# A change to a kernel

A Trainium2 kernel in raw Bass. Each change is traced through the code before it is run; then its result is given, and at the end why.

## The inputs

From the reference program:

~~~python
D_MODEL = 2048
BATCH = 1
SEQ = 256
DEPTH = 2
GRID_W = 64
CTX_LEN = 256
ROPE_THETA = 10000.0
Q_BLOCK = 128
LN_EPS = 1e-6
RMS_EPS = 1e-6
A_HEADS = 8
A_Q_LORA = 768
A_KV_LORA = 512
A_NOPE = 128
A_ROPE = 64
A_V = 128
A_SCALE = (A_NOPE + A_ROPE) ** -0.5
B_HEADS = 8
B_KV_HEADS = 2
B_GROUP = B_HEADS // B_KV_HEADS
B_HEAD_DIM = 128
B_SCALE = B_HEAD_DIM ** -0.5
A_WIDTH = A_HEADS * A_V
B_WIDTH = B_HEADS * B_HEAD_DIM
ATTN_WIDTH = A_WIDTH + B_WIDTH
ATTN_IN = A_Q_LORA + A_KV_LORA + A_ROPE + B_WIDTH + 2 * B_KV_HEADS * B_HEAD_DIM + ATTN_WIDTH
C_EXPAND = 2
C_WIDTH = C_EXPAND * D_MODEL
C_GROUPS = 16
C_GROUP_DIM = C_WIDTH // C_GROUPS
N_EVEN = (DEPTH + 1) // 2
N_ODD = DEPTH // 2
DEEPNORM_ALPHA = (2.0 * DEPTH) ** 0.25
DEEPNORM_BETA = (8.0 * DEPTH) ** -0.25
DEPTH_2 = 1
MIX_WIDTH = D_MODEL
HEAD_DIM = 128
DELTA_WIDTH = MIX_WIDTH // 2
N_DELTA_HEADS = DELTA_WIDTH // HEAD_DIM
DILATED_WIDTH = MIX_WIDTH - DELTA_WIDTH
N_BRANCH = 3
ATTN_BLOCK = 128
def setup_inputs(seed=0):
    out = dict(first_inputs(seed))
    for name, value in second_inputs(seed + 1).items():
        if name != "x":
            out[name + "_2"] = value
    return out
def setup_inputs(seed=0):
    import zlib
    import numpy as np
    out = dict(_drawn_inputs(seed))
    spreads = {}
    factors = {'ctx': 8.0,
     'c_ctx': 4.612,
     'ada_b': 8.0,
     'w_in_attn': 2.682,
     'wq_b': 8.0,
     'q_lora_norm': 8.0,
     'kv_lora_norm': 8.0,
     'wkv_b': 3.773,
     'q_norm_b': 8.0,
     'k_norm_b': 8.0,
     'norm_mix_w_2': 3.936,
     'delta_norm_w_2': 6.729,
     'norm_ffn_w_2': 11.956,
     'norm_final_w_2': 7.927}
    for name, (base, spread) in spreads.items():
        noise = np.random.default_rng([zlib.crc32(name.encode()), seed]).standard_normal(out[name].shape)
        drawn = base * np.exp(spread * noise) if base else spread * noise
        out[name] = __import__('jax').numpy.asarray(drawn.astype(out[name].dtype))
    for name, factor in factors.items():
        out[name] = (out[name] * factor).astype(out[name].dtype)
    return out
~~~

## The kernel

This version passes the check below. Parts that the changes do not touch are left out, as marked.

~~~python
from contextlib import ExitStack
import itertools
import math
import numpy as np
import concourse.bass as bass
from concourse import mybir
F32 = mybir.dt.float32
F32R = mybir.dt.float32r
I32 = mybir.dt.int32
ALU = mybir.AluOpType
ACT = mybir.ActivationFunctionType
AX = mybir.AxisListType
D = 2048
KT = 16
T = 256
UNIT = 2048
SLOTS = 4
HIGH = 3
A_SCALE = (128 + 64) ** -0.5
B_SCALE = 128 ** -0.5
SLAB = 53100
KEEP = 9360
ALPHA = 4.0 ** 0.25
# ... lines 24 to 41 left out
    cols, at, n = {}, [], 0
# ... lines 43 to 49 left out
    return cols, np.ascontiguousarray(np.concatenate(at, axis=1))
def constants():
# ... lines 52 to 67 left out
    base = [("ident", eye), ("ones", np.ones((128, 128))), ("mean", np.full((128, 128), 1.0 / D)),
# ... lines 69 to 80 left out
    up = (p[:, None] <= p[None, :]).astype(np.float32)
# ... lines 82 to 101 left out
class Linear:
    def __init__(self, name, w, kts, segs, outs, split, rows=0):
# ... lines 104 to 108 left out
        self.groups, used = [], 512
        for i, (m, cols) in enumerate(outs):
            if used + cols > 512:
                self.groups.append([])
                used = 0
            self.groups[-1].append((i, m, used, cols))
            used += cols
        self.us = []
def plan():
# ... lines 118 to 147 left out
        for x, base in (("q", 4128), ("k", 4128 + 3072), ("v", 4128 + 6144)):
# ... lines 149 to 171 left out
    for name, n in order:
        L = lin[name]
# ... lines 174 to 178 left out
LIN, UNITS, HEAD = plan()
# ... lines 180 to 185 left out
    for u, (L, k0, k1) in enumerate(UNITS):
# ... lines 187 to 192 left out
def pack_later(inputs):
    w = np.asarray(inputs["ada_w"])
    out = np.empty((len(LATER), 4, 128, 2048), np.float32)
    for n, (layer, blk) in enumerate(LATER):
# ... lines 197 to 199 left out
def pack_columns(inputs):
    return np.ascontiguousarray(np.concatenate(
        [np.asarray(inputs[src], np.float32).reshape(n, 128).T for _, src, n in COLUMNS], axis=1))
def plan_later():
    steps, ends = {}, {}
    first, n = LIN["ckv"].us[0], 0
    wq, oA, fg = LIN[("wq", 0)].us[0], LIN[("oA", 0)].us[0], LIN[("fg", 0, 0)].us[0]
    credit = 0.0
    for u in range(first, len(UNITS)):
# ... lines 209 to 211 left out
        last = LIN[("oA", 3)].us[3]
        while n < 64 and (credit >= 1 or (u == last and n < 48)):
            credit = max(0.0, credit - 1)
            steps.setdefault(u, []).append(n)
            if n % 4 == 3:
                ends.setdefault(min(u + 2, last) if n < 48 else u + 2, []).append(n // 4)
# ... lines 218 to 229 stand in the diff
    def restart(self):
        self.held = {}
    def up(self, sem, *names, by=1):
        self.held[sem] = self.held.get(sem, 0) + by
        for n in names:
            self.value[n] = (sem, self.held[sem])
        return self.handle(sem), by
    def now(self, sem):
        return self.handle(sem), self.held.get(sem, 0)
class Banks:
# ... lines 240 to 244 left out
    def claim(self, ring, name):
        i = self.turn.get(ring, 0)
        self.turn[ring] = i + 1
        b = ring[i % len(ring)]
        before = self.holds.get(b)
        self.holds[b] = name
        self.where[name] = b
        return b, before
# ... lines 253 to 255 left out
class Blank:
    def then_inc(self, sem, n):
        return self
    def wait_ge(self, sem, n):
        return self
    def dma_start(self, *a, **k):
        return self
# ... lines 263 to 266 left out
    def copy(self, *a, **k):
        return self
    def mul(self, *a, **k):
        return self
    def activation(self, *a, **k):
        return self
    def tensor_copy(self, *a, **k):
        return self
    def tensor_tensor(self, *a, **k):
        return self
# ... lines 277 to 292 left out
def program(nc, a, out, cmaps):
    with ExitStack() as ctx:
        made = {}
        def sem(name):
            if name not in made:
                made[name] = ctx.enter_context(nc.semaphore(name))
            return made[name]
        base = -(-nc.sbuf_base // 32) * 32
        ctx.enter_context(nc.sbuf_tensor("slab", [128, SLAB], F32))
        pieces = {}
        def piece(o, n, dt):
            if (o, n, dt) not in pieces:
                name = f"{'r' if dt == F32R else 'f'}_{o}_{n}"
                pieces[(o, n, dt)] = nc.alloc_sbuf_tensor_at(name, [128, n], dt, offset=base + 4 * o)
            return pieces[(o, n, dt)]
# ... lines 308 to 310 left out
        up, now = tally.up, tally.now
        def at(*name):
            if counting[0]:
                return None, 0
            s, v = tally.value[name]
            return sem(s), v
        def ps(*name):
            return psum[banks.where[name]]
        def claim(e, ring, *name):
            b, before = banks.claim(ring, name)
            if before is not None:
                e.wait_ge(*at("out", *before))
# ... lines 323 to 338 left out
            def take(self, *dims):
                return self.place(*dims)[0]
# ... lines 341 to 346 left out
        W = Region(0, UNIT * (SLOTS + HIGH))
        raw = [W.place(UNIT) for _ in range(SLOTS)]
        high = [W.place(UNIT) for _ in range(HIGH)]
        K = Region(W.size, KEEP)
        R = Region(W.size + KEEP, SLAB - KEEP - W.size)
        C = K.const("base")
# ... lines 353 to 358 left out
        def V(name, i=0, n=1):
            return col[:, first_col[name] + i:first_col[name] + i + n]
        cv, cvr = K.take(16, 2), K.place(16, 4)[1]
# ... lines 362 to 364 left out
        end, K.at = K.at, acc_at
        Sst = K.take(8, 128)
        assert K.at <= end
        X = K.take(KT, T)
# ... lines 369 to 371 left out
        cs = K.take(2, T)[0:32, :, :]
        dm = K.take(3, 16)
        ab, alg, dtb = K.take(2, 32), K.take(16), K.take(16)
        gg, bt, tg = K.take(2, 16), K.take(2, 16), K.take(2, 16)
        cum, etot, ecum = K.take(2, 2, 8), K.take(2, 2, 8), K.take(2, 2, 8)
# ... lines 377 to 388 stand in the diff
        qn, qp = qnp[:, 0:8, :], qnp[:, 8:16, :]
        HChi = gate_r
        HCT, HLT = (HChi, HCr), (HLhi, HLr)
        flat_c, flat_l = (v.rearrange("p a b -> p (a b)") for v in (HC, HL))
        kn_ = [v[:, 0:2048].rearrange("p (a b) -> p a b", a=4) for v in (flat_l, flat_c)]
# ... lines 394 to 399 stand in the diff
                    [t2[:, 1024 * i:1024 * i + 1024].rearrange("p (a b) -> p a b", a=4) for i in range(2)])
        probs = [at_place(flat_c[:, 2048:3584], flat_c[:, 0:2048]), at_place(high[0][0][:, 0:1536], high[1][0])]
        R.at = 0
        (Hf, Hlo), Hhi = R.place(KT, T), R.place(KT, T)[1]
        H = (Hhi, Hlo)
# ... lines 405 to 413 left out
        assert R.at <= R.size - UNIT
        R.at = after_H
# ... lines 416 to 425 left out
        R.at = sb_at
        Sb = R.take(3, 768)
        dq, dk, dv = ([R.take(*d) for _ in range(2)] for d in ((6, T), (6, T), (3, 2, 256)))
        mark1, R.at = R.at, mix_at
        Pt, rt = [R.take(6, T)], [R.take(512)]
        assert R.at <= mix_at + 8 * T
        R.at = mark1
# ... lines 433 to 437 left out
        R.at = mark0
# ... lines 439 to 442 left out
        R.at = 0
        gX, gY, gXT, gAT = R.take(4, 512), R.take(4, 512), R.take(4, 512), R.take(4, 512)
        assert R.at == after_H
        R.at = mark1
# ... lines 447 to 449 left out
        R.at = after_H
# ... lines 451 to 457 left out
        v4 = lambda v: v.rearrange("p (a b) -> p a b", a=4)
# ... lines 459 to 461 left out
        def unit_view(buf, u):
            L, k0, k1 = UNITS[u]
            return buf[:, 0:(k1 - k0) * L.width]
        def unit_cut(buf, u):
            L, k0, k1 = UNITS[u]
            return unit_view(buf, u).rearrange("p (k c) -> p k c", k=k1 - k0)
        def first_unit(name):
            return LIN[name].us[0]
        att = [(h, qt) for h in list(range(8, 16)) + list(range(8)) for qt in range(2)]
# ... lines 471 to 480 stand in the diff
                    *up("out_dma", ("out stored",), by=16))
            e.wait_ge(*at("out stored"))
        def mm(e, o, lhsT, rhs, start, stop):
            return e.matmul(o, lhsT, rhs, start=start, stop=stop, skip_group_check=True)
        def pe_unit(e, name, n, held, operands, ready=None):
            L = LIN[name]
            u, k0, k1 = L.us[n], L.cuts[n], L.cuts[n + 1]
            e.wait_ge(*at("lo", u) if L.split else at("landed", u))
            for kt in range(k0, k1):
                for step in (ready(kt) if ready is not None else []):
                    e.wait_ge(*at(*step))
                for q, members in enumerate(L.groups):
                    if kt == 0:
                        held[q] = claim(e, LINS, "lin", name, q)
                    for x, (i, m, off, cols) in enumerate(members):
# ... lines 496 to 508 stand in the diff
                        names.append(("used", u))
                    if names:
                        ins.then_inc(*up("pe_linear", *names))
            for blk in LATER_ENDS.get(u, []):
                pe_later_end(e, blk)
        def pe_linear(e, name, operands, ready=None, side=None, rate=1):
            held = {}
            for n in range(LIN[name].n):
# ... lines 517 to 520 left out
            e.wait_ge(*at("later summed", 4 * n + 3))
            for i in range(4):
                ins = mm(e, o[:, i:i + 1], acc[n % 2][:, i * 128:(i + 1) * 128], ones[:, 0:1], i == 0, True)
            ins.then_inc(*up("pe_ada", ("ps", "later", n)))
        def turn_four(e, o, src, sem_name, *names):
            for j in range(4):
# ... lines 527 to 544 stand in the diff
            for kt in range(4):
                c4r = cvr[:, 4 * n + kt, :]
                mm(e, held[blk][0:4, :], c4r, hi[:, kt, :], n + kt == 0, False)
                ins = mm(e, held[blk][0:2, :], c4r[:, 0:2], lo[:, kt, :], False, n + kt == 6)
            ins.then_inc(*up("pe_linear", ("used", u), *([("ps", "ada", blk)] if n == 3 else [])))
        def pe_ada_turn(e, blk):
            o = claim(e, SIDE, "adaT", blk)
            e.wait_ge(*at("const base"))
            e.wait_ge(*at("out", "ada", blk))
            for i in range(4):
                ins = mm(e, o[:, 2 * i:2 * i + 2], mrow[0:4, i * 128:(i + 1) * 128], C["twice"][0:4, :], i == 0, True)
            ins.then_inc(*up("pe_ada", ("ps", "adaT", blk)))
        def pe_head(e):
            held = {"cq": {}, "qb0": {}, "ckv": {}}
            e.wait_ge(*at("cv split"))
            for s, (name, n) in enumerate(HEAD):
                if name[0] == "ada":
                    pe_ada_unit(e, name[1], n, held)
                elif name == "ckv":
# ... lines 564 to 573 stand in the diff
            o = claim(e, SIDE, "rms", name)
            for i in range(tiles):
                if i % 2 == 0:
                    yield
                e.wait_ge(*at("rms sq", name, i))
                mm(e, o[:, 0:n], ones, tmpA[i % 2][:, 0:n], i == 0, i == tiles - 1).then_inc(
                    *up("pe_norm", ("rms mm", name, i), ("ps", "rms", name)))
        def pe_norms_first(e):
            yield from pe_rms_cols(e, "cq", 6, T)
            yield
            yield
            yield from pe_rms_cols(e, "ckv", 4, 512)
# ... lines 586 to 595 left out
        def pe_apply(e, name, slot, p, hs):
            e.wait_ge(*at("hrs", name))
            o = claim(e, SIDE, "apply", name, p)
            for x, h in enumerate(hs):
# ... lines 600 to 604 left out
        def pe_qk(e):
# ... lines 606 to 609 left out
            for p in range(5):
                if p < 4:
                    pe_apply(e, "qb", 0, p, (2 * p, 2 * p + 1))
                if p > 0:
                    e.wait_ge(*at("applied", "qb", p - 1))
# ... lines 615 to 629 left out
        def pe_attention(e):
            for i in range(NATT + 4):
                if i < NATT:
                    h, qt = att[i]
                    qq = slice(qt * 128, (qt + 1) * 128)
                    if h >= 8:
                        e.wait_ge(*at("roped", ("qb", (h - 8) // 2)))
# ... lines 637 to 766 left out
        def pe_delta(e):
# ... lines 768 to 788 left out
            for dr in range(2):
# ... lines 790 to 817 left out
                for l in range(1, 7):
                    for n in range(4):
                        o = claim(e, ALLB, "Y", dr, l, n)
                        e.wait_ge(*at("L", dr, l, n))
                        e.wait_ge(*at("X", dr, l - 1, n))
# ... lines 823 to 881 left out
        def tensor_program(e):
# ... lines 883 to 962 left out
            for tt in range(2):
                for q in range(4):
                    o = claim(e, SIDE, "fT", tt, q)
                    e.wait_ge(*at("h4", 4 * q + 3))
                    turn_four(e, o, lambda j: Hf[:, 4 * q + j, tt * 128:(tt + 1) * 128], "pe_norm", ("ps", "fT", tt, q))
        ahead_act, ahead_dve = [0], [0]
        def act_hi(e, upto):
# ... lines 970 to 978 stand in the diff
            for n in range(L.n):
                if L.split:
                    act_hi(e, L.us[n] + 2)
                run_on(side, rate[n] if isinstance(rate, list) else rate)
        def act_out(e, name, q, dst, src, *names):
            e.wait_ge(*at("ps", "lin", name, q))
            return e.copy(dst, src(ps("lin", name, q))).then_inc(*up("act_out", ("out", "lin", name, q), *names))
        whole = lambda b: b[:, :]
        pair = lambda b: two(b[:, :])
        def act_const(e, name, view):
            e.dma_start(view["all"], a["const_" + name]).then_inc(*up("const_" + name, ("const " + name,), by=16))
        def act_head(e):
            e.dma_start(col, a["columns"]).then_inc(*up("columns", ("columns",), by=16))
# ... lines 992 to 1038 stand in the diff
            e.activation(rs[:, tt, :], mv[:, tt, 1:2], ACT.Sqrt, bias=eps).then_inc(*up("act_head", ("deviation", tt)))
        def act_normalise(e, tt):
            e.wait_ge(*at("scale", tt))
# ... lines 1042 to 1052 stand in the diff
            e.wait_ge(*at("out", "xh", 3, 3))
            for x in range(4 * q, 4 * q + 4):
                v = HL[:, x, :]
                e.activation(v, v, ACT.Identity, bias=mod[0][:, x, 0:1], scale=mod[0][:, 16 + x, 0:1]).then_inc(*up("act_h"))
            e.wait_ge(*now("act_h"))
            e.copy(HLhi[:, 4 * q:4 * q + 4, :], HL[:, 4 * q:4 * q + 4, :]).then_inc(*up("act_h", ("h hi", q)))
        def act_hc(e, q):
            e.wait_ge(*at("ctx modulated", q))
            e.copy(HChi[:, 4 * q:4 * q + 4, :], HC[:, 4 * q:4 * q + 4, :]).then_inc(*up("act_h", ("hc hi", q)))
        def act_squares(e, kind, name, tiles, tmps, n):
            for i, v in enumerate(tiles):
                if i >= 2:
                    e.wait_ge(*at(kind + " mm", name, i - 2))
                e.activation(tmps[i % 2][:, 0:n], v, ACT.Square).then_inc(*up("act_norm", (kind + " sq", name, i)))
                if i % 2 == 1:
                    yield
        def act_rms_cols(e, name, tiles, n, count):
            yield from act_squares(e, "rms", name, tiles, tmpA, n)
            e.wait_ge(*at("ps", "rms", name))
            if name == "ckv":
                e.wait_ge(*at("rms", "cq", 5))
# ... lines 1074 to 1077 left out
        def act_norms_first(e):
            e.wait_ge(*at("out", "lin", "cq", 2))
            yield from act_rms_cols(e, "cq", [cq[:, i, :] for i in range(6)], T, 768)
            e.wait_ge(*at("out", "lin", "ckv", 3))
# ... lines 1082 to 1087 left out
        def act_qk(e):
# ... lines 1089 to 1093 left out
            e.wait_ge(*at("roped", ("qb", 3)))
# ... lines 1095 to 1098 left out
        def act_attention(e):
            for i in range(NATT + 4):
                if i < NATT:
                    scale = A_SCALE if att[i][0] < 8 else B_SCALE
                    if i == 0:
                        e.wait_ge(*at("used", LIN["kb"].us[1]))
                    if i == 16:
                        e.wait_ge(*at("used", LIN[("gate", 1)].us[3]))
# ... lines 1107 to 1112 left out
                if 0 <= j < NATT:
# ... lines 1114 to 1117 left out
                    e.copy(probs[j // 16][1][(j // 2) % 2][:, :, qt * 128:(qt + 1) * 128], v4(ps("tp", j)[:, :])).then_inc(
                        *up("act_att", ("out", "tp", j)))
                yield
        def act_square_sum(e, name, src, source, tmps, sq, free):
            for q in range(8):
# ... lines 1123 to 1126 left out
                e.activation(two(tmps[q % 2][:, :]), src[:, 2 * q:2 * q + 2, :], ACT.Square).then_inc(*up("act_norm", (name, "sq", q)))
# ... lines 1128 to 1131 left out
        def act_affine(e, name, layer, into):
            for i in range(0, KT, 2):
                e.wait_ge(*at(name, "done", i // 2))
                v = X[:, i, :]
                e.activation(v, v, ACT.Identity, bias=V("ln_b", 16 * layer + i), scale=V("ln_g", 16 * layer + i)).then_inc(
                    *up("act_norm", (into, "in", i)))
        def act_fourier(e, blk):
            half = blk // 4
            for gi in range(2):
# ... lines 1141 to 1143 left out
                e.copy(ac[gi], two(ps("tok", blk, gi)[:, :])).then_inc(*up("act_dft", ("out", "tok", blk, gi)))
            yield
            for gi in range(3):
                if gi < 2:
# ... lines 1148 to 1151 left out
                    e.copy(qs[gi], pq[:, :, 129:T]).then_inc(*up("act_dft", ("q kept", blk, gi)))
                    e.copy(ys[gi][:, :, 0:129:128], pq[:, :, 0:129:128]).then_inc(*up("act_dft", ("ends kept", blk, gi)))
                if gi > 0:
                    i = 4 * (blk % 4) + 2 * (gi - 1)
                    e.wait_ge(*at("fy", blk, gi - 1))
                    e.copy(fyhi[:, i:i + 2, :], fy[:, i:i + 2, :]).then_inc(*up("act_dft", ("fy hi", blk, gi - 1)))
# ... lines 1158 to 1166 left out
        def act_dilated(e, hf):
            for i in range(8):
# ... lines 1169 to 1175 left out
                if 0 <= j < 4:
# ... lines 1177 to 1181 left out
                    e.copy(dst[:, 0:4, qt * 128:(qt + 1) * 128], v4(ps("dt1", hf, j)[:, :])).then_inc(*up("act_dil", ("out", "dt1", hf, j)))
                    e.wait_ge(*at("ps", "dt2", hf, j))
                    e.copy(dst[:, 4:6, qt * 128:(qt + 1) * 128], two(ps("dt2", hf, j)[:, 0:T])).then_inc(
                        *up("act_dil", ("out", "dt2", hf, j)))
                j = i - 4
                if 0 <= j < 4 and j % 2 == 1:
                    hh = j // 2
                    e.wait_ge(*at("ps", "dtv", hf, hh))
                    e.copy(mixed[:, 8 + 2 * hf + hh, :], ps("dtv", hf, hh)[:, 0:T]).then_inc(
                        *up("act_dil", ("out", "dtv", hf, hh), ("mixed", 8 + 2 * hf + hh)))
                yield
        def act_gates(e):
            e.wait_ge(*at("gates landed"))
            e.wait_ge(*at("raw g"))
# ... lines 1196 to 1203 left out
        def act_conv(e):
            for t in range(25):
                if t > 0:
                    e.wait_ge(*at("conv", t - 1))
                    e.activation(qkv[:, t - 1, :], qkv[:, t - 1, :], ACT.Silu).then_inc(*up("act_conv", ("qkv", t - 1)))
                yield
        def act_delta(e):
            for name, slot, g0 in (("dlq", 0, 0), ("dlk", 1, 8)):
                e.wait_ge(*at("qkv", g0 + 7))
# ... lines 1213 to 1218 left out
            for c in range(2):
                for q in range(2):
                    e.wait_ge(*at("ps", "vT", c, q))
                    e.copy(qkv[:, 16 + 4 * q:20 + 4 * q, c * 128:(c + 1) * 128], v4(ps("vT", c, q)[:, :])).then_inc(
# ... lines 1223 to 1262 left out
        def act_ffn(e, b):
# ... lines 1264 to 1267 left out
            e.activation(o0, o0, ACT.Silu).then_inc(*up("act_ffn", ("fsilu", b)))
# ... lines 1269 to 1271 left out
            if half == 1 and b == 11:
                e.wait_ge(*at("used", LIN[("oX", 0, 3)].us[5]))
            e.copy(acthi[:, i:i + 2, :], act[:, i:i + 2, :]).then_inc(*up("act_ffn", ("act hi", b)))
            yield
        def scalar_program(e):
# ... lines 1277 to 1294 left out
            def gate_out(b):
                for q in range(2):
                    i = 4 * b + 2 * q
                    e.wait_ge(*at("ps", "lin", ("gate", b), q))
                    e.activation(gate[:, i:i + 2, :], pair(ps("lin", ("gate", b), q)), ACT.Silu).then_inc(
# ... lines 1300 to 1320 left out
            for q in range(8):
                e.wait_ge(*at("y", 2 * q + 1))
                e.copy(HCr[:, 2 * q:2 * q + 2, :], gate[:, 2 * q:2 * q + 2, :]).then_inc(*up("act_att", ("y hi", q)))
# ... lines 1324 to 1332 left out
            for i in range(KT):
                e.wait_ge(*at("h1 f", i))
                e.copy(Hhi[:, i, :], Hf[:, i, :]).then_inc(*up("act_norm", ("h1 hi", i)))
            side = None
            for half in range(2):
                for b in range(4):
# ... lines 1339 to 1341 left out
                    for q in range(2):
                        i = 4 * b + 2 * q
                        if half == 1 and b + q == 0:
                            e.wait_ge(*at("used", LIN[("oF", 0, 3)].us[3]))
                        e.wait_ge(*at("ps", "lin", ("fg", half, b), q))
                        e.activation(fy[:, i:i + 2, :], pair(ps("lin", ("fg", half, b), q)), ACT.Silu).then_inc(
# ... lines 1348 to 1362 left out
            e.dma_start(pos_i, a["positions_2"][0, :].partition_broadcast(32)).then_inc(*up("positions", ("positions",), by=16))
# ... lines 1364 to 1366 left out
            for i in range(KT):
                e.wait_ge(*at("h2 f", i))
                e.copy(Hhi[:, i, :], Hf[:, i, :]).then_inc(*up("act_norm", ("h2 hi", i)))
# ... lines 1370 to 1400 left out
            for b in range(2):
                act_units(e, ("z", b), conv)
                for q in range(2):
                    i = 4 * b + 2 * q
                    e.wait_ge(*at("ps", "lin", ("z", b), q))
                    e.activation(z[:, i:i + 2, :], pair(ps("lin", ("z", b), q)), ACT.Silu).then_inc(
# ... lines 1407 to 1411 left out
            act_square_sum(e, "rms ffn", X, lambda q: [("x2", 2 * q + 1)], tmpX, sqX, None)
            act_hi(e, first_unit(("ff", 0)) + 2)
            for i in range(KT):
                e.wait_ge(*at("h3 f", i))
                e.copy(Hhi[:, i, :], Hf[:, i, :]).then_inc(*up("act_norm", ("h3 hi", i)))
            side = None
            for half in range(2):
                for b in range(11 * half, 11 * half + 11):
                    act_units(e, ("ff", b), side)
                    for q in range(2):
# ... lines 1422 to 1424 left out
                        act_out(e, ("ff", b), q, cst[n % 4][:, :], whole)
# ... lines 1426 to 1429 left out
            act_square_sum(e, "rms fin", X, lambda q: [("x4", 2 * q + 1)], tmpX, sqX, ("h3 f", 15))
            for tt in range(2):
                for q in range(4):
                    e.wait_ge(*at("ps", "fT", tt, q))
                    e.copy(osb[4 * tt + q], ps("fT", tt, q)[:, :]).then_inc(
                        *up("act_norm", ("out", "fT", tt, q), ("stored row", 4 * tt + q)))
        def dve_lo(e, upto):
# ... lines 1437 to 1444 stand in the diff
                dve_later(e, n)
            for blk in LATER_ENDS.get(u, []):
                dve_later_end(e, blk)
        def dve_units(e, name, side=None, rate=1):
            L = LIN[name]
            for n in range(L.n):
                if L.split:
                    dve_lo(e, L.us[n] + 2)
                dve_after(e, L.us[n])
                run_on(side, rate[n] if isinstance(rate, list) else rate)
        def dve_later(e, n):
            j = (n // 4) % 2
            o = acc[j]
            e.wait_ge(*at("own landed", n))
            for kt in range(4):
                s = cv[:, 4 * (n % 4) + kt, 0:1]
                if n % 4 + kt == 0:
                    e.wait_ge(*(at("ps", "later", n // 4 - 2) if n >= 8 else at("cv")))
# ... lines 1463 to 1467 left out
        def dve_mod_end(e, layer, blk, n, src, *names):
            bias = V("ada_b", 48 * layer + 4 * blk, 4).unsqueeze(2).to_broadcast([128, 4, n])
            m = mod[layer][:, 4 * blk:4 * blk + 4, 0:n]
            e.tensor_tensor(m, src[:, 0:4 * n].rearrange("p (m n) -> p m n", n=n), bias, ALU.add).then_inc(
# ... lines 1472 to 1478 left out
        def dve_moments(e, tt):
            e.wait_ge(*at("x landed", tt))
            for g in range(4):
                e.bn_stats(st[:, tt, g, :], srcs[tt][:, g * 512:(g + 1) * 512]).then_inc(*up("dve_head"))
            e.wait_ge(*now("dve_head"))
            e.bn_aggr(mv[:, tt, :], st[:, tt, :, :]).then_inc(*up("dve_head", ("moments", tt)))
        def dve_scale(e, tt):
            e.wait_ge(*at("deviation", tt))
            e.reciprocal(rs[:, tt, :], rs[:, tt, :]).then_inc(*up("dve_head"))
            e.wait_ge(*now("dve_head"))
            e.scalar_tensor_tensor(nb[:, tt, :], mv[:, tt, 0:1], -1.0, rs[:, tt, :], ALU.mult, ALU.mult).then_inc(
                *up("dve_head", ("scale", tt)))
        def dve_head(e):
# ... lines 1492 to 1513 stand in the diff
            v = slice(4 * q, 4 * q + 4)
            e.tensor_tensor(HLr[:, v, :], HL[:, v, :], HLhi[:, v, :].bitcast(F32), ALU.subtract).then_inc(*up("dve_h", ("h", q)))
        def dve_hc_modulate(e, q):
            e.wait_ge(*at("out", "xh", 1, 3))
            e.wait_ge(*now("dve_mod"))
            for x in range(4 * q, 4 * q + 4):
                v = HC[:, x, :]
                e.tensor_scalar(v, v, mod[0][:, 16 + x, 1:2], mod[0][:, x, 1:2], ALU.mult, ALU.add).then_inc(
                    *up("dve_h", ("ctx modulated", q)))
        def dve_hc(e, q):
            e.wait_ge(*at("hc hi", q))
            v = slice(4 * q, 4 * q + 4)
            e.tensor_tensor(HCr[:, v, :], HC[:, v, :], HChi[:, v, :].bitcast(F32), ALU.subtract).then_inc(*up("dve_h", ("hc", q)))
        def dve_rms_cols(e, name, tiles, n, gain):
# ... lines 1528 to 1533 left out
            for i, v in enumerate(tiles):
                e.scalar_tensor_tensor(v, v, V(gain, i), sqA[:, 0:n], ALU.mult, ALU.mult).then_inc(*up("dve_norm", ("rms", name, i)))
            yield
        def dve_norms_first(e):
            yield from dve_rms_cols(e, "cq", [cq[:, i, :] for i in range(6)], T, "q_lora")
# ... lines 1539 to 1583 left out
        def dve_attention(e):
            for i in range(NATT + 4):
                if i < NATT:
                    scale = A_SCALE if att[i][0] < 8 else B_SCALE
                    e.wait_ge(*at("ps", "sc", i))
                    e.tensor_reduce(mx[:, 0, i:i + 1], ps("sc", i)[:, :], AX.X, ALU.max).then_inc(*up("dve_att"))
# ... lines 1590 to 1606 left out
        def dve_out(e, name, layer, col0, into):
            L = LIN[name]
# ... lines 1609 to 1623 left out
        def dve_layer_norm(e, name, src, dst, sq):
            e.wait_ge(*at("ps", "mean", name))
            for q in range(8):
                e.tensor_tensor(dst[:, 2 * q:2 * q + 2, :], src[:, 2 * q:2 * q + 2, :], rows2(ps("mean", name)[:, 0:T]),
                                ALU.subtract).then_inc(*up("dve_norm", (name, "cen", q), ("out", "mean", name)))
# ... lines 1629 to 1636 left out
        def dve_affine(e, name, layer, into):
            for i in range(1, KT, 2):
                e.wait_ge(*at(name, "done", i // 2))
                v = X[:, i, :]
                e.tensor_scalar(v, v, V("ln_g", 16 * layer + i), V("ln_b", 16 * layer + i), ALU.mult, ALU.add).then_inc(
                    *up("dve_norm", (into, "in", i)))
        def dve_split_H(e, name):
            for i in range(KT):
                e.wait_ge(*at(name + " hi", i))
                e.tensor_tensor(Hlo[:, i, :], Hf[:, i, :], Hhi[:, i, :].bitcast(F32), ALU.subtract).then_inc(*up("dve_norm", (name, i)))
        def dve_rms(e, name, gain, sq, h):
            dve_rstd(e, name, sq)
            for i in range(KT):
                e.scalar_tensor_tensor(Hf[:, i, :], X[:, i, :], V(gain, i), sq[:, 0:T], ALU.mult, ALU.mult).then_inc(
                    *up("dve_norm", (h, i)))
        def dve_fourier(e, blk):
            half = blk // 4
            yield
            for gi in range(3):
                if gi > 0:
                    i = 4 * (blk % 4) + 2 * (gi - 1)
                    e.wait_ge(*at("fy hi", blk, gi - 1))
                    e.tensor_tensor(fylo[:, i:i + 2, :], fy[:, i:i + 2, :], fyhi[:, i:i + 2, :].bitcast(F32), ALU.subtract).then_inc(
                        *up("dve_dft", ("fy split", half, 2 * (blk % 4) + gi - 1)))
                if gi < 2:
# ... lines 1662 to 1664 left out
                    e.tensor_tensor(Y[:, :, 1:128], pq[:, :, 1:128], Q, ALU.subtract).then_inc(*up("dve_dft"))
# ... lines 1666 to 1757 left out
        def dve_taps(e, o, s, tap, width, sem_name, *names):
            r = width // 2
            ins = e.tensor_scalar(o, s, tap(r), None, ALU.mult)
            for j in range(width):
# ... lines 1762 to 1766 left out
                lo, hi = max(0, -d), T - max(0, d)
# ... lines 1768 to 1777 left out
        def dve_delta(e):
# ... lines 1779 to 1792 left out
            for dr in range(2):
# ... lines 1794 to 1828 left out
                for l in range(1, 7):
                    for n in range(4):
# ... lines 1831 to 1835 left out
                        if l < 6:
                            e.tensor_tensor(gX[:, n, :], gX[:, n, :], ps("dX", dr, l, n)[:, :], ALU.subtract).then_inc(
# ... lines 1838 to 1845 left out
                for n, (c, hf) in enumerate(grp):
# ... lines 1847 to 1851 left out
                    if n < 2:
                        e.tensor_tensor(v4(R4), vv, c4(bv), ALU.mult).then_inc(*up("dve_delta", ("rhs", dr, n)))
                    else:
                        e.wait_ge(*at("ps", "kS", dr, n))
                        e.tensor_tensor(v4(R4), v4(ps("kS", dr, n)[:, :]), c4(ecum[:, dr, c, 4 * hf:4 * hf + 4]), ALU.mult).then_inc(
                            *up("dve_delta", ("out", "kS", dr, n)))
                        e.wait_ge(*now("dve_delta"))
                        e.tensor_tensor(v4(R4), vv, v4(R4), ALU.subtract).then_inc(*up("dve_delta"))
                        e.wait_ge(*now("dve_delta"))
                        e.tensor_tensor(v4(R4), v4(R4), c4(bv), ALU.mult).then_inc(*up("dve_delta", ("rhs", dr, n)))
                if dr == 1:
                    for n, (c, hf) in enumerate(grp):
# ... lines 1864 to 1866 left out
                        e.tensor_tensor(dst, v4(ps("o", dr, n)[:, :]), dst, ALU.add).then_inc(*up("dve_delta", ("out", "o", dr, n)))
# ... lines 1868 to 1875 left out
            for q in (4, 5, 6, 7, 0, 1, 2, 3):
                e.wait_ge(*at("mix hi", q))
                e.tensor_tensor(mixlo[:, 2 * q:2 * q + 2, :], mixed[:, 2 * q:2 * q + 2, :], Hhi[:, 2 * q:2 * q + 2, :].bitcast(F32),
                                ALU.subtract).then_inc(*up("dve_delta", ("mix split", q)))
        def dve_ffn(e, b):
# ... lines 1881 to 1890 left out
            if b == 11:
                e.wait_ge(*at("used", LIN[("oX", 0, 3)].us[5]))
# ... lines 1893 to 1896 left out
            e.wait_ge(*at("act hi", b))
            e.tensor_tensor(actlo[:, i:i + 2, :], v, acthi[:, i:i + 2, :].bitcast(F32), ALU.subtract).then_inc(
                *up("dve_ffn", ("act split", half, b % 11)))
            yield
        def vector_program(e):
# ... lines 1902 to 1916 left out
            for p in range(4):
# ... lines 1918 to 1921 left out
                for i in range(2):
                    e.wait_ge(*at("used", LIN[("gate", 1)].us[3]))
# ... lines 1924 to 1931 left out
            for q in range(8):
                e.wait_ge(*at("y hi", q))
                e.tensor_tensor(gate_r[:, 2 * q:2 * q + 2, :], gate[:, 2 * q:2 * q + 2, :], HCr[:, 2 * q:2 * q + 2, :].bitcast(F32),
                                ALU.subtract).then_inc(*up("dve_att", ("y split", q)))
            e.wait_ge(*at("X in"))
# ... lines 1937 to 1950 left out
            e.tensor_scalar(X[:, :, :], X[:, :, :], ALPHA, None, ALU.mult).then_inc(*up("dve_out"))
# ... lines 1952 to 1992 left out
            dve_lo(e, first_unit(("ff", 0)) + 2)
# ... lines 1994 to 2001 left out
                    dve_units(e, ("oX", half, b), side, [1, 1, 1, 1, 1, 1])
                    side = None
                    dve_out(e, ("oX", half, b), None, 0, ("x4",) if half else ("x3",))
            dve_rms(e, "rms fin", "fin", sqX, "h4")
        def gpsimd_program(e):
            for n in range(64):
# ... lines 2008 to 2014 stand in the diff
            for hf in range(4):
                for x, buf in (("q", dq), ("k", dk)):
                    for br in range(3):
                        v = buf[hf % 2][0:32, 2 * br:2 * br + 2, :]
                        e.wait_ge(*at("sine", 1))
# ... lines 2020 to 2027 left out
            for dr in range(2):
                tri, lev = ec["upto" if dr == 0 else "from"], "f" if dr == 0 else "b"
                for m in range(4):
                    G = v4(gG[:, m, :])
                    e.wait_ge(*at("exp G", dr, m))
                    e.tensor_tensor(G, G, b4(tri), ALU.mult).then_inc(*up("pool_delta", ("masked G", dr, m)))
                for l in range(7):
                    for m in range(4):
# ... lines 2036 to 2038 left out
                        e.tensor_tensor(v4(gL[:, m, :]), v4(gAT[:, m, :]), b4(ec[f"{lev}{l}"]), ALU.mult).then_inc(
# ... lines 2040 to 2081 left out
~~~

## The check

Each version is built for the chip and then run in the instruction-level simulator with its race detector on. The run must end, and the outputs must be finite and agree with the reference within bounds. A version can fail by a data race, a semaphore race, a deadlock, NaN or inf, wrong values, a read of memory that it has not written, or a refusal by the build. The simulator fills memory that was never written with NaN and refuses most reads of bytes that still belong to an earlier tile.

## Change 1, to the kernel above

~~~diff
--- before.py
+++ after.py
@@ -218,12 +218,23 @@
             n += 1
     return steps, ends
 LATER_STEPS, LATER_ENDS = plan_later()
-MOMENT_SLOT = {1: 2, 2: 3, 5: 0, 6: 1}
-NORM_SLOT = {5: 2, 6: 3, 9: 0, 10: 1}
-TURN_SLOT = {6: 2, 7: 3, 11: 0, 12: 1}
+RAW_OF = [u % 6 if u < len(HEAD) - 4 else u % SLOTS for u in range(len(UNITS))]
+HIGH_OF = [u % 4 if u < len(HEAD) - 4 else u % HIGH for u in range(len(UNITS))]
+def before(of):
+    last, out = {}, []
+    for u, b in enumerate(of):
+        out.append(last.get(b))
+        last[b] = u
+    return out
+RAW_BEFORE, HIGH_BEFORE = before(RAW_OF), before(HIGH_OF)
+MOMENT_SLOT = {2: 2, 3: 3, 6: 0, 7: 1}
+NORM_SLOT = {5: 2, 7: 3, 10: 0, 11: 1}
+TURN_SLOT = {3: ("xT", 2, 0), 4: ("xT", 2, 2), 5: ("xT", 3, 0), 6: ("xT", 3, 2), 7: ("xh", 2, 0), 8: ("xh", 2, 2),
+             9: ("xh", 3, 0), 10: ("xh", 3, 2), 12: ("xh", 0, 0), 13: ("xh", 0, 2), 14: ("xh", 1, 0), 15: ("xh", 1, 2)}
 ADA_SLOT = {s + 1: name[1] for s, (name, n) in enumerate(HEAD) if name[0] == "ada" and n == 3}
 LAST_BLOCK = dict(zip((4, 1, 5, 2, 6, 3, 7), (0, 4, 1, 5, 2, 6, 3)))
-LAT_SLOT = {s: blk - 4 for s, blk in ADA_SLOT.items() if blk >= 4}
+H_SLOT = {12: 0, 17: 1, 28: 2, 39: 3}
+CTX_SLOT = {20: 0, 23: 1, 32: 2, 41: 3}
 class Tally:
     def __init__(self, handle):
         self.handle, self.held, self.value = handle, {}, {}
@@ -377,12 +388,14 @@
         (HC, HCr), (HL, HLr) = R.place(KT, T), R.place(KT, T)
         mark = R.at
         xt, ct = R.take(2, D), R.take(2, D)
-        mrow = R.take(512)
         R.at = (R.size - UNIT) // 8 * 8
+        raw.append((piece(R.base + R.at, UNIT, F32), piece(R.base + R.at, UNIT, F32R)))
         own = R.take(4, 512)
         R.at = mark
         gate, gate_r = R.place(KT, T)
         cq, ckv, kpe = R.take(6, T), R.take(4, 512), R.take(512)
+        high.append((piece(R.base + R.at, UNIT, F32), piece(R.base + R.at, UNIT, F32R)))
+        raw.insert(4, (piece(R.base + R.at + UNIT, UNIT, F32), piece(R.base + R.at + UNIT, UNIT, F32R)))
         qb, kb, vb = R.take(8, T), R.take(2, 512), R.take(4, T)
         fc = R.const("first")
         qnp, HLhi = R.place(KT, T)
@@ -394,6 +407,7 @@
         va_ = [v[:, 2048:4096].rearrange("p (a b) -> p a b", a=4) for v in (flat_l, flat_c)]
         tmpA = [R.take(512) for _ in range(2)]
         sqA = R.take(512)
+        mrow = tmpA[0]
         assert R.at <= R.size - UNIT
         def at_place(p3, t2):
             return (p3.rearrange("p (a b) -> p a b", a=3),
@@ -471,10 +485,10 @@
         NATT = len(att)
         def sync_program(e):
             for u, (L, k0, k1) in enumerate(UNITS):
-                if u >= SLOTS:
-                    e.wait_ge(*at("used", u - SLOTS))
+                if RAW_BEFORE[u] is not None:
+                    e.wait_ge(*at("used", RAW_BEFORE[u]))
                 src = a["units"][OFFSETS[u]:OFFSETS[u + 1]].rearrange("(p c) -> p c", p=128)
-                e.dma_start(unit_view(raw[u % SLOTS][0], u), src).then_inc(*up(f"w_slot{u % SLOTS}", ("landed", u), by=16))
+                e.dma_start(unit_view(raw[RAW_OF[u]][0], u), src).then_inc(*up(f"w_slot{RAW_OF[u]}", ("landed", u), by=16))
             for i in range(8):
                 e.wait_ge(*at("stored row", i))
                 e.dma_start(out[0, (i // 4) * 128:(i // 4 + 1) * 128, (i % 4) * 512:(i % 4 + 1) * 512], osb[i]).then_inc(
@@ -496,13 +510,13 @@
                         o = held[q][0:m, off:off + cols]
                         first, last = kt == 0 and x == 0, kt == L.kts - 1
                         if L.split:
-                            hi = unit_cut(high[u % HIGH][1], u)[:, kt - k0, :]
-                            lo = unit_cut(raw[u % SLOTS][1], u)[:, kt - k0, :]
+                            hi = unit_cut(high[HIGH_OF[u]][1], u)[:, kt - k0, :]
+                            lo = unit_cut(raw[RAW_OF[u]][1], u)[:, kt - k0, :]
                             mm(e, o, *operands(kt, i, hi, 0), first, False)
                             mm(e, o, *operands(kt, i, hi, 1), False, False)
                             ins = mm(e, o, *operands(kt, i, lo, 0), False, last)
                         else:
-                            w = unit_cut(raw[u % SLOTS][0], u)[:, kt - k0, :]
+                            w = unit_cut(raw[RAW_OF[u]][0], u)[:, kt - k0, :]
                             ins = mm(e, o, *operands(kt, i, w), first, last)
                     names = [("ps", "lin", name, q)] if kt == L.kts - 1 else []
                     if kt == k1 - 1 and q == len(L.groups) - 1:
@@ -527,18 +541,18 @@
                 ins = e.transpose(o[:, j * 128:(j + 1) * 128], src(j), ident)
             return ins.then_inc(*up(sem_name, *names))
         srcs = [ct[:, 0, :], ct[:, 1, :], xt[:, 0, :], xt[:, 1, :]]
-        def pe_turn_x(e, kind, tt):
+        def pe_turn_x(e, kind, tt, g0):
             if kind == "xT":
                 e.wait_ge(*at("const base"))
                 e.wait_ge(*at("x landed", tt))
             else:
                 e.wait_ge(*at("normed", tt))
-            for g in range(4):
+            for g in (g0, g0 + 1):
                 o = claim(e, LINS, kind, tt, g)
                 turn_four(e, o, lambda j: srcs[tt][:, (4 * g + j) * 128:(4 * g + j + 1) * 128], "pe_head", ("ps", kind, tt, g))
         def pe_ada_unit(e, blk, n, held):
             u = LIN[("ada", blk)].us[n]
-            hi, lo = unit_cut(high[u % HIGH][1], u), unit_cut(raw[u % SLOTS][1], u)
+            hi, lo = unit_cut(high[HIGH_OF[u]][1], u), unit_cut(raw[RAW_OF[u]][1], u)
             if n == 0:
                 held[blk] = claim(e, SIDE, "ada", blk)
             e.wait_ge(*at("lo", u))
@@ -564,10 +578,8 @@
                     pe_unit(e, name, n, held[name], both, lambda kt: [("hc", kt // 4)] if kt % 4 == 0 else [])
                 else:
                     pe_unit(e, name, n, held[name], plain, lambda kt: [("h", kt // 4)])
-                if s in (2, 3):
-                    pe_turn_x(e, "xT", s)
                 if s in TURN_SLOT:
-                    pe_turn_x(e, "xh", TURN_SLOT[s])
+                    pe_turn_x(e, *TURN_SLOT[s])
                 if s in ADA_SLOT:
                     pe_ada_turn(e, ADA_SLOT[s])
         def pe_rms_cols(e, name, tiles, n):
@@ -970,9 +982,9 @@
             for u in range(ahead_act[0], min(upto + 1, len(UNITS))):
                 if UNITS[u][0].split:
                     e.wait_ge(*at("landed", u))
-                    if u >= HIGH:
-                        e.wait_ge(*at("used", u - HIGH))
-                    e.copy(unit_view(high[u % HIGH][1], u), unit_view(raw[u % SLOTS][0], u)).then_inc(*up("w_hi", ("hi", u)))
+                    if HIGH_BEFORE[u] is not None:
+                        e.wait_ge(*at("used", HIGH_BEFORE[u]))
+                    e.copy(unit_view(high[HIGH_OF[u]][1], u), unit_view(raw[RAW_OF[u]][0], u)).then_inc(*up("w_hi", ("hi", u)))
             ahead_act[0] = max(ahead_act[0], upto + 1)
         def act_units(e, name, side=None, rate=1):
             L = LIN[name]
@@ -992,47 +1004,54 @@
             for t in range(2):
                 e.dma_start(xt[:, t, :], a["x"][0, t * 128:(t + 1) * 128, :]).then_inc(*up(f"x_in{t}", ("x landed", 2 + t), by=16))
             act_const(e, "base", C)
-            for t in range(2):
-                e.dma_start(ct[:, t, :], a["ctx"][0, t * 128:(t + 1) * 128, :]).then_inc(*up(f"ctx_in{t}", ("x landed", t), by=16))
+            e.wait_ge(*at("columns"))
+            e.activation(cv[:, :, 0], V("c", 0, 16), ACT.Silu).then_inc(*up("act_head", ("cv0",)))
+            e.activation(cv[:, :, 1], V("c_ctx", 0, 16), ACT.Silu).then_inc(*up("act_head", ("cv",)))
+            e.wait_ge(*now("act_head"))
+            e.copy(cvr[:, :, 0:2], cv).then_inc(*up("act_head", ("cv hi",)))
+            for s, (name, n) in enumerate(HEAD):
+                late = s in (38, 39, 40)
+                if not late:
+                    act_hi(e, s + 3)
+                act_head_side(e, s)
+                if late:
+                    act_hi(e, s + 3)
+        def act_more_loads(e):
             act_const(e, "first", fc)
             for n, d in enumerate(("fwd", "bwd")):
                 e.dma_start(alg[:, 8 * n:8 * n + 8], a[f"a_log_{d}_2"][0, :].partition_broadcast(128)).then_inc(
                     *up("gates_in", ("gates landed",), by=16))
                 e.dma_start(dtb[:, 8 * n:8 * n + 8], a[f"dt_bias_{d}_2"][0, :].partition_broadcast(128)).then_inc(
                     *up("gates_in", ("gates landed",), by=16))
-            e.wait_ge(*at("columns"))
-            e.activation(cv[:, :, 0], V("c", 0, 16), ACT.Silu).then_inc(*up("act_head", ("cv0",)))
-            e.activation(cv[:, :, 1], V("c_ctx", 0, 16), ACT.Silu).then_inc(*up("act_head", ("cv",)))
-            e.wait_ge(*now("act_head"))
-            e.copy(cvr[:, :, 0:2], cv).then_inc(*up("act_head", ("cv hi",)))
-            for s, (name, n) in enumerate(HEAD):
-                act_hi(e, s + 2)
-                if s - 1 in (2, 3):
-                    for g in range(4):
-                        e.wait_ge(*at("ps", "xT", s - 1, g))
-                        e.mul(X[:, 4 * g:4 * g + 4, (s - 3) * 128:(s - 2) * 128], v4(ps("xT", s - 1, g)[:, :]), ALPHA).then_inc(
-                            *up("act_head", ("out", "xT", s - 1, g), ("X in",)))
-                if s in NORM_SLOT:
-                    act_normalise(e, NORM_SLOT[s])
-                if s - 1 in MOMENT_SLOT:
-                    act_deviation(e, MOMENT_SLOT[s - 1])
-                if s - 1 in TURN_SLOT:
-                    act_turned(e, TURN_SLOT[s - 1])
-                if s in ADA_SLOT:
-                    blk = ADA_SLOT[s]
-                    if blk in LAST_BLOCK:
-                        e.wait_ge(*at("ps", "adaT", LAST_BLOCK[blk]))
-                    e.wait_ge(*at("ps", "ada", blk))
-                    e.copy(mrow[0:4, :], ps("ada", blk)[0:4, :]).then_inc(*up("act_head", ("out", "ada", blk)))
-                if s == LIN["ckv"].us[0]:
-                    for q in range(3):
-                        act_out(e, "cq", q, cq[:, 2 * q:2 * q + 2, :], pair)
-                    for q in range(2):
-                        act_out(e, "qb0", q, qb[:, 2 * q:2 * q + 2, :], pair)
-                if s - 2 in LAT_SLOT:
-                    act_h(e, LAT_SLOT[s - 2])
-                if s - 5 in LAT_SLOT:
-                    act_hc(e, LAT_SLOT[s - 5])
+        def act_head_side(e, s):
+            if s == 2:
+                for t in range(2):
+                    e.dma_start(ct[:, t, :], a["ctx"][0, t * 128:(t + 1) * 128, :]).then_inc(*up(f"ctx_in{t}", ("x landed", t), by=16))
+            if s == 36:
+                act_more_loads(e)
+            if s - 1 in TURN_SLOT:
+                kind, tt, g0 = TURN_SLOT[s - 1]
+                for g in (g0, g0 + 1):
+                    act_turned(e, kind, tt, g)
+            if s in NORM_SLOT:
+                act_normalise(e, NORM_SLOT[s])
+            if s - 1 in MOMENT_SLOT:
+                act_deviation(e, MOMENT_SLOT[s - 1])
+            if s in ADA_SLOT:
+                blk = ADA_SLOT[s]
+                if blk in LAST_BLOCK:
+                    e.wait_ge(*at("ps", "adaT", LAST_BLOCK[blk]))
+                e.wait_ge(*at("ps", "ada", blk))
+                e.copy(mrow[0:4, :], ps("ada", blk)[0:4, :]).then_inc(*up("act_head", ("out", "ada", blk)))
+            if s == LIN["ckv"].us[0]:
+                for q in range(3):
+                    act_out(e, "cq", q, cq[:, 2 * q:2 * q + 2, :], pair)
+                for q in range(2):
+                    act_out(e, "qb0", q, qb[:, 2 * q:2 * q + 2, :], pair)
+            if s in H_SLOT:
+                act_h(e, H_SLOT[s])
+            if s - 1 in CTX_SLOT:
+                act_hc(e, CTX_SLOT[s - 1])
         def act_deviation(e, tt):
             e.wait_ge(*at("moments", tt))
             e.wait_ge(*at("const base"))
@@ -1042,11 +1061,13 @@
             if tt >= 2:
                 e.wait_ge(*at("ps", "xT", tt, 3))
             e.activation(srcs[tt], srcs[tt], ACT.Identity, bias=nb[:, tt, :], scale=rs[:, tt, :]).then_inc(*up("act_head", ("normed", tt)))
-        def act_turned(e, tt):
-            for g in range(4):
-                e.wait_ge(*at("ps", "xh", tt, g))
-                e.copy((HC, HL)[tt // 2][:, 4 * g:4 * g + 4, (tt % 2) * 128:(tt % 2 + 1) * 128], v4(ps("xh", tt, g)[:, :])).then_inc(
-                    *up("act_head", ("out", "xh", tt, g)))
+        def act_turned(e, kind, tt, g):
+            e.wait_ge(*at("ps", kind, tt, g))
+            o = v4(ps(kind, tt, g)[:, :])
+            if kind == "xT":
+                e.mul(X[:, 4 * g:4 * g + 4, (tt - 2) * 128:(tt - 1) * 128], o, ALPHA).then_inc(*up("act_head", ("out", kind, tt, g), ("X in",)))
+            else:
+                e.copy((HC, HL)[tt // 2][:, 4 * g:4 * g + 4, (tt % 2) * 128:(tt % 2 + 1) * 128], o).then_inc(*up("act_head", ("out", kind, tt, g)))
         def act_h(e, q):
             e.wait_ge(*at("mod", 0, q))
             e.wait_ge(*at("mod", 0, 4 + q))
@@ -1437,8 +1458,8 @@
             for u in range(ahead_dve[0], min(upto + 1, len(UNITS))):
                 if UNITS[u][0].split:
                     e.wait_ge(*at("hi", u))
-                    e.tensor_tensor(unit_view(raw[u % SLOTS][1], u), unit_view(raw[u % SLOTS][0], u),
-                                    unit_view(high[u % HIGH][1], u).bitcast(F32), ALU.subtract).then_inc(*up("w_lo", ("lo", u)))
+                    e.tensor_tensor(unit_view(raw[RAW_OF[u]][1], u), unit_view(raw[RAW_OF[u]][0], u),
+                                    unit_view(high[HIGH_OF[u]][1], u).bitcast(F32), ALU.subtract).then_inc(*up("w_lo", ("lo", u)))
             ahead_dve[0] = max(ahead_dve[0], upto + 1)
         def dve_after(e, u):
             for n in LATER_STEPS.get(u, []):
@@ -1492,22 +1513,26 @@
             e.wait_ge(*at("cv hi"))
             e.tensor_tensor(cvr[:, :, 2:4], cv, cvr[:, :, 0:2].bitcast(F32), ALU.subtract).then_inc(*up("dve_head", ("cv split",)))
             for s, (name, n) in enumerate(HEAD):
-                dve_lo(e, s + 2)
+                late = s in (38, 39, 40)
+                if not late:
+                    dve_lo(e, s + 3)
                 if s in MOMENT_SLOT:
                     dve_moments(e, MOMENT_SLOT[s])
                 if s - 2 in MOMENT_SLOT:
                     dve_scale(e, MOMENT_SLOT[s - 2])
-                if s - 1 in ADA_SLOT:
-                    blk = ADA_SLOT[s - 1]
+                if s in ADA_SLOT:
+                    blk = ADA_SLOT[s]
                     e.wait_ge(*at("columns"))
                     e.wait_ge(*at("ps", "adaT", blk))
                     dve_mod_end(e, 0, blk, 2, ps("adaT", blk), ("out", "adaT", blk))
-                if s - 3 in LAT_SLOT:
-                    dve_h(e, LAT_SLOT[s - 3])
-                if s - 4 in LAT_SLOT:
-                    dve_hc_modulate(e, LAT_SLOT[s - 4])
-                if s - 6 in LAT_SLOT:
-                    dve_hc(e, LAT_SLOT[s - 6])
+                if s - 1 in H_SLOT:
+                    dve_h(e, H_SLOT[s - 1])
+                if s in CTX_SLOT:
+                    dve_hc_modulate(e, CTX_SLOT[s])
+                if s - 2 in CTX_SLOT:
+                    dve_hc(e, CTX_SLOT[s - 2])
+                if late:
+                    dve_lo(e, s + 3)
                 dve_after(e, s)
         def dve_h(e, q):
             e.wait_ge(*at("h hi", q))
@@ -2008,7 +2033,7 @@
                 if n > 0:
                     e.wait_ge(*at("later summed", n - 1))
                 else:
-                    e.wait_ge(*at("hi", LIN["qb0"].us[3]))
+                    e.wait_ge(*at("used", max(u for u in range(len(HEAD) - 4) if RAW_OF[u] == 5)))
                 e.dma_start(own, a["later"][n // 4, n % 4].rearrange("p (k c) -> p k c", k=4)).then_inc(
                     *up("own_slot", ("own landed", n), by=16))
             n = 0
~~~

### Trace

1. Hunks in order.
 - Tables: `RAW_OF`, `HIGH_OF` and their `_BEFORE` lists, plus new `MOMENT_SLOT`, `NORM_SLOT`, `TURN_SLOT`, `H_SLOT` and `CTX_SLOT`.
 - Layout: a fourth high buffer and raw buffers 4 and 5 are placed in R, and `mrow` becomes `tmpA[0]`.
 - Sync: the waits and `w_slot` names follow `RAW_OF`.
 - PE: the views follow the tables, and each turn does two groups instead of four.
 - Scalar: `act_hi` uses the table and the head runs `act_hi(e, s + 3)`. Side work moves to `act_head_side`; `ct` loads move to s = 2 and further loads to s = 36.
 - Vector: `dve_lo(e, s + 3)`, with new slots for the modulate steps.
 - Pool: `own` waits on the last unit that used raw 5.

2. Buffer order. `raw` holds four entries, the append makes `own`'s bytes index 4, and `raw.insert(4, ...)` pushes them to 5. `RAW_OF[u] == 5` in the pool program therefore names `own`'s bytes. That closes.

3. Do the new buffers overlap live data? With `mark` = 8192 words, `xt` and `ct` end at 16384. Then `gate` 4096, `cq` 1536, `ckv` 2048 and `kpe` 512 also end at 16384. high[3] is 16384..18432, which is `qb`'s place. raw[4] is 18432..20480, the place of `kb` and `vb`. `fc` starts at 20480 and is clear of both.

4. Can `mrow` in `tmpA[0]` be overwritten before PE reads it? The square into `tmpA[0]` comes after the head on ScalarE. Earlier, `act_h(e, 3)` waits `("mod", 0, 7)`, which VectorE posts after `("ps", "adaT", 7)`. PE's last read of `mrow` is done by then, and block 7 is the last in `LAST_BLOCK`. Closed.

5. How long is HEAD? Blocks 0..7 of ada take four units each: 32. cq has 6 outputs of 128 rows, so width 768 and 16 k-tiles. 2048 // 768 = 2 per unit gives 8 units. qb0 has four output tiles, width 512, and its `us[3]` is its last: 4 units. The plan's lines are left out, but spacing 17, 28, 39 in `H_SLOT` matches 8 ada units plus 3 linear ones per step. That gives cq and qb0 at 16-18, 27-29, 38-40 and 41-43, with ckv's first unit N = 44. Packing cq's 12288 columns needs at least 6 units, so N cannot fall to 40.

6. ckv's unit count. Four output tiles of 512 columns (`("out", "lin", "ckv", 3)` is the last awaited) make width 512 and four units, 44..47. `len(HEAD) - 4` = 44 then falls exactly at ckv's start, which fits the author's boundary.

7. Slots over the boundary. Raw: 43→1, 44→0 (before 42), 45→1 (43), 46→2 (38), 47→3 (39). High: 41→1, 42→2, 43→3, 44→2 (before 42), 45→0 (before 40), 46→1 (before 41), 47→2 (before 44). No buffer is reused without a wait on its last user.

8. Early trips. At s = 0 `act_hi(e, 3)` fills units 0..3 with no used-wait. At s = 12 it does unit 15, waiting `used` 11, then `act_h(e, 0)`. PE reaches 11 with `lo` 11 from VectorE's s = 8. At s = 12 VectorE's `dve_lo(e, 15)` waits a `hi` that ScalarE issued before `act_h`. No cycle there.

9. Do the turns wrap into banks held by cq? The last turn is at s = 15 and cq starts at 16. Two claims per turn are drained by `act_turned` at s + 1. That closes on this order.

10. Slots 38..40, the late ones. At s = 38 ScalarE copies `mrow` first, then fills unit 41 behind `used` 37. VectorE finishes `mod` for block 7, then does `lo` 41. At 39 `act_h(e, 3)` precedes unit 42, and at 40 VectorE's `dve_h` precedes `lo` 43. PE at 41 needs h 3 and gets it. Progress continues to 43.

11. s = 43 on ScalarE: `act_hi(e, 46)` waits `used` 41 and landing of 46, which needs `used` 38. PE meets both.

12. s = 44 on ScalarE. 44 is not in (38, 39, 40), so `act_hi(e, s + 3)` runs before `act_head_side`. For u = 47 it executes `e.wait_ge(*at("used", HIGH_BEFORE[u]))`, which is `used` 44. The copies that free cq's and qb0's banks, `act_out(e, "cq", q, ...)` for 3 groups and `act_out(e, "qb0", q, ...)` for 2, stand under `if s == LIN["ckv"].us[0]` in the side work, behind this wait on the same queue.

13. Can PE finish unit 44 without those copies? At kt == 0, `held[q] = claim(e, LINS, "lin", name, q)` runs for each ckv group, and `claim` waits `("out", *before)`. cq holds 3 banks, qb0 2, ckv wants 4: nine banks. The Trainium skill's PSUM page gives 8 banks per partition, and SIDE takes some of them. At least one ckv claim must therefore land on a cq or qb0 bank, whatever LINS is, and wait for its `out`.

14. The cycle: ScalarE waits `used` 44; PE, in unit 44, waits `("out", "lin", "cq", ...)` or the qb0 equivalent; that increment comes from ScalarE after its wait. The old text called `act_hi(e, s + 2)` at s = 44, whose unit 46 waited `used` 43, which PE could reach. One more unit of lookahead closes the loop.

15. Does a width of 576 for ckv change this? It would give six units 44..49, boundary 46. Unit 46 would take high 1 with before 45, so `act_hi(e, 46)` at s = 43 would wait `used` 45, behind the same claims. The cycle stands there too. The plan lines are left out, so N and the cuts are derived from widths and slot tables.

16. Remaining places. `qb` group 0 overwrites high[3]'s first 512 columns only after `ps` of that group, and PE matmuls complete in order. The `own` DMA waits for unit 41's use. Neither gives an earlier fault. The ranked finding is the two-way wait at the start of ckv, independent of timing. The forecast is a stop there, with no output stored.

Verdict before the run: it deadlocks (chance of passing: 15 in 100).

### Result

The version deadlocked.

~~~text
DeadlockException: Deadlock detected!
simulate(): machine quiescent with 48 timeline(s) still parked — deadlock:
  core 0 I-1259: parked on SemWait { wait: SyncWait { sync_type: semaphore, id: 119, ant_name: Some("act_out"), wait_mode: sem_ge_imm, wait_value: Some(1), wait_reg: None }, receive_overhead_ns: 29 }
  core 0 I-1278: parked on DeviceAc
~~~

## Trying a fix

Steps 12 to 14 found it: the printed line parks on `act_out` >= 1, the value of `("out", "lin", "cq", 0)`, before the message is cut. ScalarE needs those copies before `act_hi` for unit 47; making ckv's first slot `late` does that without losing any lookahead.

~~~diff
--- before.py
+++ after.py
@@ -1011,5 +1011,5 @@
             e.copy(cvr[:, :, 0:2], cv).then_inc(*up("act_head", ("cv hi",)))
             for s, (name, n) in enumerate(HEAD):
-                late = s in (38, 39, 40)
+                late = s in (38, 39, 40, LIN["ckv"].us[0])
                 if not late:
                     act_hi(e, s + 3)
~~~

At slot 44 the five copies wait only for groups finished by unit 43, whose `lo` came at slot 40. PE can then claim all ckv banks, post `used` 44 and release unit 47. Later fills wait `used` 45 to 47 with no new ckv claim. VectorE only waits for `hi` 47. The remaining risks are the derived four-unit length of ckv and a race hidden until now in the reused bytes of `qb`, `kb` or `tmpA`. Chance of passing: 77 in 100.

The patched version passed the check.

The run confirms that the cycle is gone and that no race or wrong value shows behind it; the patched version was not run on a chip. The patch cures the fault and keeps `s + 3` at every slot. At slot 44 unit 47's high copy now queues behind the five bank copies; it could not have run before all of them anyway, since `used` 44 needs at least one. VectorE's `late` tuple needs no twin entry, since none of those copies wait for its work at that slot.

## Why change 1 failed

The rule, from the code, is that an in-order queue cannot reach an increment that stands behind its own unmet wait, when that wait needs another engine which in turn needs the increment. Before the change `s + 2` protected these lines: at s = 44 the fill stopped at unit 46, whose wait named a unit before ckv. The cycle lies in the semaphores, so a chip would hang too.

The trace in hindsight. The trace's forecast was right, and its cause is the real one. Steps 12 to 14 decided it. Steps 5, 6, 9 and 10 rest on left-out plan lines, and the pass agrees with them. It also settles step 15: with six ckv units the cycle would already stand at s = 43, where the patched version still fills ahead of the side work, so that version could not have passed. Steps 2 to 4 and 16 found no unordered reuse of the new buffers' bytes, and the patched version, which keeps that layout, passed.

To carry over. When the lookahead of a prefetch on an in-order queue grows, find at each phase boundary which unit its reuse wait names, and check whether that unit needs any increment that stands later on the same queue, here the copies that free a PSUM bank.
